# A change to a kernel

A Trainium2 kernel in raw Bass. Each change is traced through the code before it is run; then its result is given, and at the end why.

## The inputs

From the reference program:

~~~python
D_MODEL = 1024
BATCH = 1
SEQ = 256
DEPTH = 2
CHUNK = 64
Q_BLOCK = 128
PLE_DIM = 256
D_FF = 2816
CONV_DIM = 512
CONV_GROUPS = 8
CONV_K = 3
N_HEADS = 8
NOPE_DIM = 128
ROPE_DIM = 64
V_DIM = 128
Q_LORA = 384
KV_LORA = 256
ROPE_THETA = 10000.0
EPS = 1e-6
QK_DIM = NOPE_DIM + ROPE_DIM
ATTN_SCALE = QK_DIM ** -0.5
IN_SPLITS = (CONV_DIM, CONV_DIM, CONV_DIM, Q_LORA, KV_LORA, ROPE_DIM, D_MODEL, D_MODEL)
IN_COLS = sum(IN_SPLITS)
GLA_HEADS = 4
GLA_DK = D_MODEL // 2 // GLA_HEADS
GLA_DV = D_MODEL // GLA_HEADS
GLA_GATE_RANK = 16
GLA_TAU = 16.0
GLA_CHUNK = 64
NSA_HEADS = 16
NSA_GROUPS = 4
NSA_HPG = NSA_HEADS // NSA_GROUPS
NSA_HEAD_DIM = D_MODEL // NSA_HEADS
CMP_BLOCK = 32
CMP_STRIDE = 16
CMP_HIDDEN = 256
SLC_BLOCK = 64
SLC_TOP_N = 16
WINDOW = 512
ROPE_THETA_2 = 500000.0
ROT_DIM = NSA_HEAD_DIM // 4
N_EXPERTS = 16
N_EXPERT_GROUPS = 4
EXPERTS_PER_GROUP = N_EXPERTS // N_EXPERT_GROUPS
TOP_K = 2
D_FF_EXPERT = D_MODEL // 4
DN_ALPHA = (2 * DEPTH) ** 0.25
def setup_inputs(seed=0):
    out = dict(first_inputs(seed))
    for name, value in second_inputs(seed + 1).items():
        if name != "x":
            out[name + "_2"] = value
    return out
def setup_inputs(seed=0):
    import zlib
    import numpy as np
    out = dict(_drawn_inputs(seed))
    spreads = {}
    factors = {'nsa_cmp_pe_2': 2.721}
    for name, (base, spread) in spreads.items():
        noise = np.random.default_rng([zlib.crc32(name.encode()), seed]).standard_normal(out[name].shape)
        drawn = base * np.exp(spread * noise) if base else spread * noise
        out[name] = __import__('jax').numpy.asarray(drawn.astype(out[name].dtype))
    for name, factor in factors.items():
        out[name] = (out[name] * factor).astype(out[name].dtype)
    return out
~~~

## The kernel

This version passes the check below. Parts that the changes do not touch are left out, as marked.

~~~python
import math
from contextlib import ExitStack, contextmanager
import numpy as np
import concourse.bass as bass
from concourse import mybir
F32 = mybir.dt.float32
F32R = mybir.dt.float32r
BF16 = mybir.dt.bfloat16
I32 = mybir.dt.int32
ALU = mybir.AluOpType
ACT = mybir.ActivationFunctionType
AX = mybir.AxisListType
P = 128
T = 256
TT = T // P
D = 1024
KD = D // P
DEPTH = 2
DFF = 2816
CONV = 512
QL, KVL, ROPE, NOPE, VD, NH = 384, 256, 64, 128, 128, 8
# ... lines 22 to 24 left out
EPS, LN_EPS = 1e-6, 1e-5
GH, GDK, GDV, GRANK, GTAU = 4, 128, 256, 16, 16.0
NHEADS, NG, HPG, DH = 16, 4, 4, 64
# ... lines 28 to 31 left out
NE, EG = 16, 4
# ... lines 33 to 121 left out
    seen = end[None, None, :] <= pos[:, :, None]
# ... lines 123 to 232 left out
    def more(self, sem, n=1, tag=""):
        key = sem.name + tag
        self.count[key] = self.count.get(key, 0) + n
        return self.at(sem, tag)
    def at(self, sem, tag=""):
# ... lines 238 to 246 left out
        before = dict(self.count)
# ... lines 248 to 255 left out
def two_blocks(nc, per_trip, stream, consts, masks, smalls, x_in, p_in, pos_in, out):
    n_units = stream.shape[0]
    with ExitStack() as ctx:
        def sb(name, shape, dt=F32):
            return ctx.enter_context(nc.sbuf_tensor(name, shape, dt))
        def sem(name):
            return ctx.enter_context(nc.semaphore(name))
# ... lines 263 to 285 left out
        y_hi, y_lo = y_both[:, 0], y_both[:, 1]
# ... lines 287 to 289 left out
        psa = ctx.enter_context(nc.psum_tensor("psa", [P, 4, 512], F32))
        psd = ctx.enter_context(nc.psum_tensor("psd", [P, 4, 512], F32))
# ... lines 292 to 297 left out
        def view(at, *shape):
            n = math.prod(shape)
            v = arena[:, at:at + n]
            if len(shape) == 1:
                return v
            names = "abcd"[:len(shape)]
            return v.rearrange(f"p ({' '.join(names)}) -> p {' '.join(names)}",
                               **{c: s for c, s in zip(names, shape)})
# ... lines 306 to 314 left out
        ident, ones = const("ident"), const("ones")
# ... lines 316 to 375 left out
        token_h, token_l = (t[:].rearrange("p k t -> p (k t)").rearrange("p (a d) -> p a d", a=TT)
                            for t in (y_hi, y_lo))
# ... lines 378 to 385 left out
        tok_rstd, tok_shift = stats[:, 52:54], stats[:, 54:56]
        rms_by_token = stats[:, 56:58]
        turn_psd = [psd_of(b) for b in range(4)]
        turn_rest = [psd_of(2), psd_of(3), psa_of(1), psa_of(3)]
        nsa_q = view(0, KD, T)
        nsa_ks = view(2048, 2, 2, T)
# ... lines 392 to 399 stand in the diff
        nsa_vc = view(14336, 2, 2, P)
        nsa_hid_rows = view(11264, 2, CHID)
# ... lines 402 to 409 stand in the diff
        nsa_kc = view(15728, 2, 2, 16)
# ... lines 411 to 417 stand in the diff
        pool_ready = sem("pool_ready")
        raw_full = [sem(f"raw_full{s}") for s in range(SLOTS + 3)]
        raw_rest = [sem(f"raw_rest{s}") for s in range(SLOTS)]
        hi_done = sem("hi_done")
        lo_done = sem("lo_done")
        unit_done = sem("unit_done")
# ... lines 424 to 438 left out
        xh_ready = sem("xh_ready")
# ... lines 440 to 442 left out
        exp_done = sem("exp_done")
        p_ready = sem("p_ready")
        t_done = sem("t_done")
        pt_ready = sem("pt_ready")
        pv_done = sem("pv_done")
        o_done = sem("o_done")
# ... lines 449 to 453 left out
        pt_copied = sem("pt_copied")
        for_act = sem("for_act")
        for_pe = sem("for_pe")
        act_out = sem("act_out")
        pe_out = sem("pe_out")
        pe_to_act = sem("pe_to_act")
# ... lines 460 to 466 stand in the diff
        h_scaled, r_scaled = sem("h_scaled"), sem("r_scaled")
        z_done = sem("z_done")
        moments_known = sem("moments_known")
        tok_rstd_ready = sem("tok_rstd_ready")
        shift_ready = sem("shift_ready")
        first_normal, second_normal = sem("first_normal"), sem("second_normal")
# ... lines 473 to 563 left out
        def _(pool):
# ... lines 565 to 581 left out
            pool.tensor_copy(ident_bf[:], ident).then_inc(pool_ready, 1)
# ... lines 583 to 587 left out
            for padded in (nsa_hidr, nsa_vc, nsa_kc, nsa_rows, nsa_ks, nsa_kw):
# ... lines 589 to 591 left out
            pool.tensor_tensor(x32[:], nsa_q, const("cosk").unsqueeze(1).broadcast_to([P, KD, T]),
                               ALU.mult).then_inc(queries_by_cos, 1)
            for kind in range(2):
                pool.wait_ge(keys_copied, kind + 1)
                pool.tensor_tensor(x32[:, 2 * kind:2 * kind + 2, :], nsa_k32[:, kind],
                                   const("cosk").unsqueeze(1).broadcast_to([P, 2, T]),
                                   ALU.mult).then_inc(keys_by_cos, 1)
# ... lines 599 to 609 stand in the diff
            seen = Seen("act", per_trip)
            seen.more(unit_done, SLOTS, "result")
            ring = [0]
            def step(ins):
                ins.then_inc(act_step, 1)
                act.wait_ge(act_step, seen.more(act_step))
            moe_ring = []
            def split_hi():
                s = ring[0] % SLOTS
                ring[0] += 1
                if moe_ring:
# ... lines 621 to 623 left out
                    act.activation(w_hi[:, s, :], raws[r], ACT.Copy).then_inc(hi_done, 2)
# ... lines 625 to 627 left out
                act.activation(w_hi[:, s, UNIT_HALVES[0]], raw[:, s, UNIT_HALVES[0]], ACT.Copy).then_inc(hi_done, 1)
                act.wait_ge(raw_rest[s], seen.more(raw_rest[s], 16))
                act.activation(w_hi[:, s, UNIT_HALVES[1]], raw[:, s, UNIT_HALVES[1]], ACT.Copy).then_inc(hi_done, 1)
            def split_x(pieces, src, hi, to=0):
                for a, b in pieces:
                    act.wait_ge(x32_ready, seen.more(x32_ready))
                    act.activation(hi[:, to + a:to + b, :], src[:, a:b, :], ACT.Copy).then_inc(xh_ready, 1)
            def operand_piece(j, gains, hi):
                act.wait_ge(norm_in, seen.more(norm_in))
                for k in (2 * j, 2 * j + 1):
                    ins = act.activation(hi[:, k, :], h[:, k, :], ACT.Copy, scale=gains[:, k:k + 1])
                ins.then_inc(xh_ready, 1)
# ... lines 640 to 656 left out
            def inverse_root(mean_square, features=D, eps=EPS):
# ... lines 658 to 660 left out
                act.activation(rstd[:], rstd[:], ACT.Exp, scale=-0.5).then_inc(rstd_ready, 1)
            def token_norm(i, z, banks, split=False):
# ... lines 663 to 665 left out
                act.activation(tok_rstd, tok_rstd, ACT.Exp, scale=-0.5).then_inc(tok_rstd_ready, 1)
                act.wait_ge(shift_ready, seen.more(shift_ready))
                for tt in range(TT):
                    act.activation(normal(tt, 1), z(tt, 1), ACT.Identity, scale=tok_rstd[:, tt:tt + 1],
                                   bias=tok_shift[:, tt:tt + 1]).then_inc(second_normal, 1)
# ... lines 671 to 682 left out
                def high(j):
                    lo, hi = PIECES[j]
                    act.activation(x_hi[:, lo:hi, :], h[:, lo:hi, :], ACT.Copy).then_inc(xh_ready, 1)
# ... lines 686 to 701 left out
            def feed_forward(gains, to):
# ... lines 703 to 705 left out
                for i in range(FF_TRIPS):
                    acc = hidden_banks(i)
                    act.wait_ge(unit_done, seen.more(unit_done, tag="result"))
                    act.activation(act_gate[:], acc[:, 0:2, T:2 * T], ACT.Copy).then_inc(low_copied, 1)
# ... lines 710 to 713 left out
                    act.activation(side[:, 0, :], acc[:, 2, T:2 * T], ACT.Copy).then_inc(low_copied, 1)
                    act.wait_ge(unit_done, seen.more(unit_done, tag="result"))
                    act.activation(side[:, 1, :], acc[:, 3, T:2 * T], ACT.Copy).then_inc(low_copied, 1)
                    split_hi()
                    act.wait_ge(side_ready, seen.more(side_ready))
                    act.activation(hid_both[:, 2 * i:2 * i + 2, 0, :], side[:], ACT.Copy).then_inc(hid_hi, 1)
# ... lines 720 to 728 left out
            def moe(last):
                def tokens_hi(half):
                    for tt in range(TT):
                        act.wait_ge(token_out, seen.more(token_out))
                        act.activation(token_h[:, tt, 512 * half:512 * half + 512], token_banks[2 * half + tt],
                                       ACT.Copy).then_inc(token_hi, 1)
                def slots(j):
                    act.wait_ge(gathered, seen.more(gathered))
                    act.activation(slots_of[0][:, :, 2 * j:2 * j + 2, :],
                                   psd_of(j).rearrange("p (k b s) -> p b k s", k=2, s=P), ACT.Copy).then_inc(slots_hi, 1)
# ... lines 739 to 742 left out
                def hidden_hi(n):
                    act.wait_ge(moe_turned, seen.more(moe_turned))
                    act.activation(hid_h[:, n % 2], psa[:, 2 + n % 2, 0:SIDE].rearrange("p (k s) -> p k s", k=2),
                                   ACT.Copy).then_inc(moe_hid_hi, 1)
                def out_hi(b):
                    for half in range(2):
# ... lines 749 to 752 left out
                        act.activation(y_h[:, b, 512 * half:512 * half + 512], psd[:, 2 * b + half, :],
                                       ACT.Copy).then_inc(moe_out_hi, 1)
# ... lines 755 to 762 left out
                for n in range(TILES):
# ... lines 764 to 767 left out
                    if n == 0:
                        act.wait_ge(one_hot_turned, seen.more(one_hot_turned))
                        act.activation(one_hot_t, psa[:, 3, :].rearrange("p (b t) -> p b t", b=TT),
                                       ACT.Copy).then_inc(one_hot_copied, 1)
# ... lines 772 to 779 left out
            def attention(items, scale, probs, probs_t):
                act.preload_act_table(ACT.Exp)
                for t in range(items + 4):
                    if 0 <= t - 2 < items:
                        act.wait_ge(t_done, seen.more(t_done))
                        act.activation(probs_t[t % 2], psd[:, t % 2, 0:384], ACT.Copy).then_inc(pt_ready, 1)
                    if t < items:
                        act.wait_ge(nmax_ready, seen.more(nmax_ready))
                        b = 8 * (t % 4)
                        act.activation(probs[:, t % 3, 0:P], psa[:, (t + 2) % 4, 0:P], ACT.Exp,
                                       bias=stats[:, b + 2:b + 3], scale=scale, accum_out=stats[:, b + 4:b + 5])
                        act.activation(probs[:, t % 3, P:384], psa[:, (t + 2) % 4, P:384], ACT.Exp,
                                       bias=stats[:, b + 3:b + 4], scale=scale,
                                       accum_out=stats[:, b + 5:b + 6]).then_inc(exp_done, 1)
                    if 0 <= t - 4:
                        i = t - 4
                        act.wait_ge(pv_done, seen.more(pv_done))
                        act.activation(y_hi[:, i, :], psd[:, 2 + i % 2, 0:T], ACT.Copy).then_inc(xh_ready, 1)
# ... lines 798 to 801 left out
            for l in range(DEPTH):
# ... lines 803 to 817 left out
                act.activation(rstd_low[:], rstd_low[:], ACT.Exp, scale=-0.5).then_inc(rstd_ready, 1)
# ... lines 819 to 829 left out
                units(2, lambda j: act.activation(q_n[:, 4 * j:4 * j + 4, :], four(j), ACT.Copy).then_inc(act_evac, 1))
                units(1, lambda j: act.activation(keys_n, psd[:].rearrange("p a (b t) -> p (a b) t", b=2),
                                                  ACT.Copy).then_inc(act_evac, 1))
# ... lines 833 to 838 left out
                act.activation(x_hi[:, 6:8, :], p_all[:, bass.ds(l * 2, 2), :], ACT.Copy).then_inc(act_out, 1)
                feed_forward(gain("ple"), y_hi)
                units(2, lambda j: act.activation(g_mla[:, 4 * j:4 * j + 4, :], four(j), ACT.Copy).then_inc(gate_out, 1))
# ... lines 842 to 865 left out
            act.activation(gla_t, gla_t, ACT.Ln, bias=1.0).then_inc(act_out, 1)
# ... lines 867 to 870 left out
            act.activation(gla_kend, gla_t, ACT.Exp, scale=1.0 / GTAU).then_inc(act_out, 1)
# ... lines 872 to 881 left out
            step(act.activation(gla_rs, psd[:, 0:2, :].rearrange("p a (b t) -> p (a b) t", b=2), ACT.Ln,
                                bias=LN_EPS, scale=1.0 / GDV))
            act.activation(gla_rs, gla_rs, ACT.Exp, scale=-0.5).then_inc(rstd_ready, 1)
# ... lines 885 to 893 left out
            for a in range(2):
                units(1)
                act.wait_ge(x32_ready, seen.more(x32_ready))
                for i0 in (0, 8):
                    act.activation(by_block(y_hi, a)[:, i0:i0 + 8, 0:60].rearrange("p i (c g) -> p i c g", g=NG),
                                   block_tokens(a, i0), ACT.Copy)
                act.activation(by_block(y_hi, a)[:, :, 60:62], pe_both, ACT.Copy).then_inc(xh_ready, 1)
# ... lines 901 to 908 left out
            act.preload_act_table(ACT.Exp)
            act.wait_ge(for_act, seen.more(for_act))
            act.activation(nsa_p, nsa_s, ACT.Exp).then_inc(act_out, 1)
            units(1)
            split_hi()
            act.wait_ge(unit_done, seen.more(unit_done, tag="result"))
            for tt in range(TT):
                ins = act.activation(nsa_v[:, :, tt],
                                     psa[:, tt, :].rearrange("p (b g d) -> p b g d", b=2, g=NG), ACT.Copy)
            ins.then_inc(evac, 1)
# ... lines 919 to 943 stand in the diff
            moe(last=True)
            token_norm(3, scattered, turn_rest)
        @block.vector
        def _(dve):
            seen = Seen("dve", per_trip)
            seen.more(unit_done, SLOTS, "result")
            ring = [0]
            def step(ins):
                ins.then_inc(dve_step, 1)
                dve.wait_ge(dve_step, seen.more(dve_step))
            def mark(signal):
                dve.drain().then_inc(signal, 1)
            def settle():
                dve.drain()
            moe_ring = []
            def split_lo():
                s = ring[0] % SLOTS
                ring[0] += 1
                if moe_ring:
                    r = moe_ring.pop(0)
                    dve.wait_ge(hi_done, seen.more(hi_done, 2))
                    dve.tensor_tensor(w_lo[:, s, :], raws[r], w_hi[:, s, :], ALU.subtract).then_inc(lo_done, 2)
                    return
                for c in UNIT_HALVES:
                    dve.wait_ge(hi_done, seen.more(hi_done))
                    dve.tensor_tensor(w_lo[:, s, c], raw[:, s, c], w_hi[:, s, c], ALU.subtract).then_inc(lo_done, 1)
            def split_lo_half(half):
                s, c = ring[0] % SLOTS, UNIT_HALVES[half]
                dve.wait_ge(hi_done, seen.more(hi_done))
                dve.tensor_tensor(w_lo[:, s, c], raw[:, s, c], w_hi[:, s, c], ALU.subtract).then_inc(lo_done, 1)
                ring[0] += half
            def split_x(pieces, src, hi, lo, to=0):
                for a, b in pieces:
                    dve.wait_ge(xh_ready, seen.more(xh_ready))
                    dve.tensor_tensor(lo[:, to + a:to + b, :], src[:, a:b, :], hi[:, to + a:to + b, :],
                                      ALU.subtract).then_inc(x_ready, 1)
            def operand_lo(j, gains, to):
                dve.wait_ge(xh_ready, seen.more(xh_ready))
# ... lines 982 to 986 left out
            def fold_squares():
                dve.wait_ge(sq_ready, seen.more(sq_ready))
                step(dve.tensor_tensor(x32[:, 0:4, :], x32[:, 0:4, :], x32[:, 4:8, :], ALU.add))
                dve.tensor_tensor(x32[:, 0:2, :], x32[:, 0:2, :], x32[:, 2:4, :], ALU.add).then_inc(folded, 1)
# ... lines 991 to 997 left out
            def token_norm(i, z, banks, chunks, split=False):
# ... lines 999 to 1005 left out
                for tt in range(TT):
                    dve.tensor_scalar(normal(tt, 0), z(tt, 0), tok_mv[:, tt, 0:1], tok_rstd[:, tt:tt + 1],
                                      ALU.subtract, ALU.mult).then_inc(first_normal, 1)
# ... lines 1009 to 1038 left out
            def fold_halves():
                dve.tensor_tensor(x32[:, 0:2, :], x32[:, 0:2, :], x32[:, 4:6, :], ALU.add).then_inc(folded, 1)
            def feed_forward(gains, to):
# ... lines 1042 to 1044 left out
                for i in range(FF_TRIPS):
# ... lines 1046 to 1061 left out
                    dve.tensor_tensor(hid_both[:, k, 1, :], side[:], hid_both[:, k, 0, :], ALU.subtract).then_inc(hid_ready, 1)
# ... lines 1063 to 1092 left out
            def attention(items, scale, probs):
                for t in range(items + 5):
                    if 0 <= t - 5:
                        i = t - 5
                        dve.wait_ge(xh_ready, seen.more(xh_ready))
                        dve.tensor_tensor(y_lo[:, i, :], psd[:, 2 + i % 2, 0:T], y_hi[:, i, :],
                                          ALU.subtract).then_inc(o_done, 1)
# ... lines 1100 to 1106 left out
                    if 0 <= t - 1 < items:
                        u = t - 1
                        b = 8 * (u % 4)
                        dve.wait_ge(exp_done, seen.more(exp_done))
# ... lines 1111 to 1113 left out
                        dve.tensor_scalar(pu[:, P:384], pu[:, P:384], stats[:, b + 7:b + 8], None,
                                          ALU.mult).then_inc(p_ready, 1)
# ... lines 1116 to 1126 left out
            for l in range(DEPTH):
# ... lines 1128 to 1133 left out
                def low(j):
# ... lines 1135 to 1226 left out
                def merge(j):
                    m = merged[:, 2 * j:2 * j + 2, :]
                    step(dve.tensor_tensor(side[:], pair(j), g_mla[:, 2 * j:2 * j + 2, :], ALU.mult))
                    dve.tensor_tensor(m, m, side[:], ALU.add).then_inc(x32_ready, 1)
# ... lines 1231 to 1307 left out
            dve.tensor_tensor(gla_t.rearrange(by_chunk, c=CHUNK),
                              b_c[:, :, CHUNK - 1:CHUNK].broadcast_to([P, n_c, CHUNK]), b_c,
                              ALU.subtract).then_inc(for_act, 1)
# ... lines 1311 to 1392 left out
            def moe(last):
# ... lines 1394 to 1402 left out
                def slots(j):
                    dve.wait_ge(slots_hi, seen.more(slots_hi))
                    ks = slice(2 * j, 2 * j + 2)
                    dve.tensor_tensor(slots_of[1][:, :, ks, :], psd_of(j).rearrange("p (k b s) -> p b k s", k=2, s=P),
                                      slots_of[0][:, :, ks, :].bitcast(F32), ALU.subtract).then_inc(slots_lo, 1)
# ... lines 1408 to 1412 left out
                def hidden_lo(n):
                    dve.wait_ge(moe_hid_hi, seen.more(moe_hid_hi))
                    dve.tensor_tensor(hid_l[:, n % 2], psa[:, 2 + n % 2, 0:SIDE].rearrange("p (k s) -> p k s", k=2),
                                      hid_h[:, n % 2].bitcast(F32), ALU.subtract).then_inc(moe_hid_lo, 1)
                def out_lo(b):
                    for half in range(2):
                        c = slice(512 * half, 512 * half + 512)
                        dve.wait_ge(moe_out_hi, seen.more(moe_out_hi))
                        dve.tensor_tensor(y_l[:, b, c], psd[:, 2 * b + half, :], y_h[:, b, c].bitcast(F32),
                                          ALU.subtract).then_inc(moe_out_lo, 1)
                moe_ring.extend(moe_raws(ring[0] % SLOTS)[3:])
                dve.wait_ge(scores_ready, seen.more(scores_ready))
                bias = small("b_router").unsqueeze(1).broadcast_to([P, TT, NE])
# ... lines 1426 to 1432 left out
                dve.tensor_tensor_scan(r_upto, const("carry"), r_win, 0.0, ALU.mult, ALU.add).then_inc(counted, 1)
# ... lines 1434 to 1456 left out
                dve.tensor_tensor(r_tmp.rearrange(by_token, a=TT), r_sel.rearrange(by_token, a=TT),
                                  r_den.unsqueeze(2).broadcast_to([P, TT, NE]), ALU.mult).then_inc(gates_ready, 1)
# ... lines 1459 to 1485 left out
            def shifted(kind):
                dst = nsa_c32[:, kind].rearrange("p (q s) t -> p q s t", s=2)
                src = pair(kind)
                low, high = slice(0, DH), slice(DH, P)
# ... lines 1490 to 1496 left out
            def block_low(a):
                dve.wait_ge(xh_ready, seen.more(xh_ready))
# ... lines 1499 to 1502 left out
                dve.tensor_tensor(by_block(y_lo, a)[:, :, 60:62], pe_both, by_block(y_hi, a)[:, :, 60:62],
                                  ALU.subtract).then_inc(x_ready, 1)
# ... lines 1505 to 1528 left out
            g_c = nsa_gates.rearrange("p a (h r) -> p a h r", r=3)
            top, total, share, seen_gate = (nsa_st[:, i, :] for i in range(4))
# ... lines 1531 to 1538 left out
            dve.tensor_tensor(nsa_hid, hid[:, :, 0:60], stats[:, 32:36].unsqueeze(2).broadcast_to([P, 4, 60]),
                              ALU.add).then_inc(for_act, 1)
# ... lines 1541 to 1560 left out
            for j in range(2):
                for s in range(2):
                    r = slice(32 * (2 * j + s), 32 * (2 * j + s) + 32)
                    dve.tensor_copy(nsa_vc[r, :, j, DH * s:DH * s + DH],
                                    psd[r, 2, 0:NG * DH].rearrange("p (q s d) -> p q s d", q=2, s=2)[:, :, s, :])
            def rope_keys(kind, dst, products):
                keys, tmp = nsa_k32[:, kind], x32[:, 2 * kind:2 * kind + 2, :]
                dve.wait_ge(keys_by_cos, kind + 1)
                step(dve.tensor_tensor(keys, products, const("sink").unsqueeze(1).broadcast_to([P, 2, T]), ALU.mult))
                for half in range(2):
                    r = slice(half * DH, (half + 1) * DH)
                    dve.tensor_tensor(dst[r, :, half, :], keys[r], tmp[r], ALU.add)
            dve.wait_ge(pe_out, seen.more(pe_out, 3))
            cm = const("cmask").rearrange("p (a c) -> p a c", a=TT)[:, :, 0:16].unsqueeze(2)
            step(dve.tensor_tensor(nsa_s, psd[:, 0, :].rearrange("p (a h c) -> p a h c", a=TT, c=16),
                                   cm.broadcast_to([P, TT, NHEADS, 16]), ALU.add))
            rows_s = nsa_s.rearrange("p a h c -> p (a h) c")
            rows_p = nsa_p.rearrange("p a h c -> p (a h) c")
            nrow = TT * NHEADS
            step(dve.tensor_reduce(top, rows_s, AX.X, ALU.max))
            dve.tensor_tensor(rows_s, rows_s, top.unsqueeze(2).broadcast_to([P, nrow, 16]),
                              ALU.subtract).then_inc(for_act, 1)
            rope_keys(0, nsa_ks, pair(3))
            dve.wait_ge(act_out, seen.more(act_out))
            step(dve.tensor_reduce(total, rows_p, AX.X, ALU.add))
            step(dve.reciprocal(share, total))
            step(dve.tensor_tensor(share, share, seen_gate, ALU.mult))
            dve.tensor_tensor(nsa_rows.rearrange("p a h c -> p (a h) c")[:, :, 0:16], rows_p,
                              share.unsqueeze(2).broadcast_to([P, nrow, 16]), ALU.mult).then_inc(for_pe, 1)
            rope_keys(1, nsa_kw, pair(2))
            mark(for_pe)
            mark(arena_free)
# ... lines 1593 to 1630 stand in the diff
            split_lo()
            moe(last=True)
            token_norm(3, scattered, turn_rest, 2)
        @block.tensor
        def _(pe):
            seen = Seen("pe", per_trip)
            seen.more(lo_done, 2 * SLOTS)
# ... lines 1638 to 1644 left out
            def settle(leave=0):
                while len(pending) > leave:
                    signal = pending.pop(0)
                    pe.wait_ge(signal, seen.more(signal))
            def product(out, w, x, first, last, weights_move=False):
                (wh, wl), (xh, xl) = w, x
                for n, (a, b) in enumerate(((wh, xh), (wh, xl), (wl, xh))):
                    lhs, rhs = (b, a) if weights_move else (a, b)
                    ins = pe.matmul(out, lhs, rhs, start=first and n == 0, stop=last and n == 2,
                                    skip_group_check=True)
                return ins
            def parts(s, a, b):
# ... lines 1657 to 1710 left out
            def out_projection(first_wait=(), ready=x_ready, late_residual=False):
                for j in range(4):
                    s = take()
                    if j == 3 and late_residual:
                        projected_residual(3)
                    for tt in range(TT):
                        t0 = slice(tt * P, tt * P + P)
                        for k in range(KD):
                            if j == 0 and tt == 0 and k in first_wait:
                                pe.wait_ge(ready, seen.more(ready))
                            ins = product(psa[:, j, tt * T:tt * T + T], parts(s, k * SIDE, k * SIDE + SIDE),
                                          (y_hi[:, k, t0], y_lo[:, k, t0]), False, k == KD - 1, True)
                    ins.then_inc(unit_done, 1)
# ... lines 1724 to 1733 left out
            def feed_forward(operand=x):
                def gate_up(acc, part, waits=()):
                    def block(j, ks):
# ... lines 1737 to 1740 left out
                        for k in ks:
                            _, lo = parts(s, (2 * k + j) * P, (2 * k + j + 1) * P)
                            ins = pe.matmul(out[:, 0:T], lo, operand[0][:, k, :], start=False, stop=k == KD - 1,
                                            skip_group_check=True)
# ... lines 1745 to 1770 left out
                for u in range(FF_TRIPS):
                    s = take()
                    first, after = PER_UNIT * u, PER_UNIT * u + PER_UNIT
                    for b in range(first // HB, (after - 1) // HB + 1):
                        out = output_bank(b)
                        here = range(max(first, b * HB), min(after, b * HB + HB))
                        for place in here:
# ... lines 1778 to 1783 left out
                            pe.matmul(out, parts(s, at * P, at * P + P)[0], hid_both[:, k], start=k == 0, stop=False,
                                      skip_group_check=True)
# ... lines 1786 to 1796 left out
            def moe():
# ... lines 1798 to 1826 left out
                for k in range(KD):
                    if k == KD // 2:
                        pe.wait_ge(tokens_known, seen.more(tokens_known))
                    for tt in range(TT):
                        for i in range(2):
                            ins = pe.matmul(psd[:, k // 2, (k % 2) * T:(k % 2) * T + T], token[i][:, tt, k * P:k * P + P],
                                            one_hot[:, tt, :], start=tt == 0 and i == 0, stop=tt == 1 and i == 1,
                                            skip_group_check=True)
# ... lines 1835 to 1865 left out
                def scatter(piece, blocks):
                    half, tt = piece // 2, piece % 2
                    for b in blocks:
                        for y_part in (y_h, y_l):
                            ins = pe.matmul(scatter_banks[piece], one_hot_t[:, b, tt * P:tt * P + P],
                                            y_part[:, b, 512 * half:512 * half + 512],
                                            start=b == 0 and y_part is y_h, stop=b == 1 and y_part is y_l,
                                            skip_group_check=True)
# ... lines 1874 to 1878 left out
                for half in range(2):
                    pe.matmul(psd[:, 2 + half, 0:16], zero[:, 0:P], zero[:, 0:16], start=True, stop=False,
                              skip_group_check=True)
                pe.wait_ge(gates_ready, seen.more(gates_ready))
                for b in range(TT):
                    for tt in range(TT):
                        ins = pe.matmul(psa[:, 2, b * NE:b * NE + NE], one_hot_f[:, tt, b * P:b * P + P],
                                        r_tmp[:, tt * NE:tt * NE + NE], start=b == 0 and tt == 0, stop=tt == 1,
                                        skip_group_check=True)
# ... lines 1888 to 1922 left out
            def attention(items, mask, scores, lhs_v, probs, probs_t, meanwhile):
                def score(t):
                    out = psa[:, (t + 2) % 4, 0:384]
                    diagonal(out, mask)
                    for tt in range(TT):
                        keys = P * (tt + 1)
# ... lines 1929 to 1938 left out
                def weigh(t):
                    pe.wait_ge(pt_ready, seen.more(pt_ready))
                    if t >= 2:
                        pe.wait_ge(o_done, seen.more(o_done))
                    out = psd[:, 2 + t % 2, 0:T]
                    v0, v1 = lhs_v(t)
                    pe.matmul(out, v0, probs_t[t % 2][:, 0:T], start=True, stop=False, skip_group_check=True)
                    pe.matmul(out[:, P:T], v1, probs_t[t % 2][:, T:384], start=False, stop=True,
                              skip_group_check=True).then_inc(pv_done, 1)
# ... lines 1948 to 1962 left out
            for l in range(DEPTH):
# ... lines 1964 to 2014 left out
                dense(2, KD, 2, y, signal=None, first_wait=(KD - 2, KD - 1), ready=o_done)
# ... lines 2016 to 2093 left out
            for i in range(GH):
                for dv in range(2):
                    v0 = i * GDV + dv * P
                    for tt in range(TT):
                        pe.matmul(psa[:, i, dv * T + tt * P:dv * T + tt * P + P], gla_v[:, tt, v0:v0 + P],
                                  gla_scores[:, 2 * i + tt, :], start=dv == 0 and tt == 0, stop=False,
                                  skip_group_check=True)
# ... lines 2101 to 2197 left out
            settle()
# ... lines 2199 to 2201 left out
            for tt in range(TT):
                for j in range(KD):
                    c = tt * T + 32 * j
                    ins = pe.matmul(psd[:, 0, c:c + 32], nsa_q[:, j, tt * P:tt * P + P],
                                    nsa_kc[:, j // 4].rearrange("p a c -> p (a c)"),
                                    start=True, stop=True, skip_group_check=True)
            ins.then_inc(pe_out, 1)
            for m in range(2):
                s = take()
                for k in range(4):
                    kt = 4 * m + k
                    for tt in range(TT):
                        t0 = slice(tt * P, tt * P + P)
                        ins = product(psa[:, tt, :], parts(s, 512 * k, 512 * k + 512),
# ... lines 2216 to 2218 left out
            pe.wait_ge(for_pe, seen.more(for_pe))
            for gr in range(NG):
                for tt in range(TT):
                    ins = pe.transpose(psd[:, 2 + gr // 2, (gr % 2) * T + tt * P:(gr % 2) * T + tt * P + P],
                                       nsa_rows[:, tt, 4 * gr:4 * gr + 4, :].rearrange("p a c -> p (a c)"), ident)
            ins.then_inc(pe_to_act, 1)
            settle()
# ... lines 2226 to 2232 stand in the diff
                    ins = pe.matmul(out[:, P * tt:P * tt + keys], nsa_q[:, i, tt * P:tt * P + P],
                                    (nsa_ks, nsa_kw)[branch][:, i // 4, side_of, 0:keys], start=False, stop=tt == 1,
# ... lines 2235 to 2287 stand in the diff
def kernel(**inputs):
    import concourse.bacc as bacc
    from concourse.bass_utils import run_bass_kernel_spmd
    a = {name: np.asarray(v) for name, v in inputs.items()}
    def by_feature(m):
        return np.ascontiguousarray(rows(np.ascontiguousarray(m.T)))
    arrays = {
# ... lines 2295 to 2299 left out
        "p_in": np.concatenate([by_feature(a["p"][l, 0]) for l in range(DEPTH)], 1),
        "pos_in": np.ascontiguousarray(np.broadcast_to(a["positions"][0][None], (P, T))),
    }
    def program(per_trip):
        nc = bacc.Bacc("TRN2", target_bir_lowering=False, num_devices=1)
        aps = [nc.dram_tensor(n, v.shape, mybir.dt.from_np(v.dtype), kind="ExternalInput").ap()
               for n, v in arrays.items()]
# ... lines 2307 to 2315 left out
~~~

## The check

Each version is built for the chip and then run in the instruction-level simulator with its race detector on. The run must end, and the outputs must be finite and agree with the reference within bounds. A version can fail by a data race, a semaphore race, a deadlock, NaN or inf, wrong values, a read of memory that it has not written, or a refusal by the build. The simulator fills memory that was never written with NaN and refuses most reads of bytes that still belong to an earlier tile. The race detector takes semaphore waits and drains, with what follows from them, as order. Queue order serves between TensorE's matmuls and transposes, except in the row-tile case below; on another engine it does not order a compute instruction's write after an earlier compute instruction's read, whatever the distance. It also counts as data races, when nothing orders them, two engines on one PSUM bank and 32-partition quadrant, reads included; two matmuls from different row tiles of one tiling mode into one bank and quadrant; and two Pool instructions in which different Q7 cores both read or both write the same 16 partitions, the cores being counted from each operand's start partition. A wait on an engine's compute instruction covers its earlier compute instructions. Most reads of SBUF or PSUM bytes last written under another tensor's name are refused, padding included.

## Change 1, to the kernel above

~~~diff
--- before.py
+++ after.py
@@ -392,8 +392,6 @@
         nsa_kw = view(3072, 2, 2, T)
         nsa_rows = view(4096, TT, NHEADS, 32)
         nsa_v = view(6144, 2, TT, NG, DH)
-        nsa_parts = view(7168, 2, 2 * T)
-        nsa_sum = view(8192, 2, T)
         nsa_k32 = view(9216, 2, 2, T)
         nsa_c32 = view(11264, 2, NG, T)
         nsa_hidr = view(13312, 2, NG, P)
@@ -402,8 +400,8 @@
         nsa_s = view(12288, TT, NHEADS, 16)
         nsa_p = view(12800, TT, NHEADS, 16)
         nsa_pt = view(11264, NG, T)
-        nsa_probs = view(12288, 3, 384)
-        nsa_probs_t = [view(13440 + 384 * i, 384) for i in range(2)]
+        nsa_probs = view(7168, 4, 384)
+        nsa_probs_t = view(12288, 4, 384)
         nsa_hid = view(15360, 4, 60)
         nsa_kcm = view(15600, 64)
         nsa_kct = view(15664, 64)
@@ -411,7 +409,7 @@
         nsa_gates = view(15984, TT, 48)
         nsa_st = view(16080, 4, 32)
         nsa_top = view(16208, 4, 2)
-        nsa_den, nsa_share = view(16216, 2, 8), view(16232, 2, 8)
+        nsa_den, nsa_share = view(16216, 4, 2), view(16224, 4, 2)
         stream_in = sem("stream_in")
         inputs_in = sem("inputs_in")
         consts_in = sem("consts_in")
@@ -460,7 +458,7 @@
         dve_step = sem("dve_step")
         act_step = sem("act_step")
         heads_read = sem("heads_read")
-        parts_ready, summed, o_summed = sem("parts_ready"), sem("summed"), sem("o_summed")
+        share_ready, o_summed = sem("share_ready"), sem("o_summed")
         odd_pt_ready = sem("odd_pt_ready")
         act_evac = sem("act_evac")
         low_copied, first_half = sem("low_copied"), sem("first_half")
@@ -599,11 +597,11 @@
             pool.wait_ge(arena_free, 3)
             pool.iota(slot_ids, [[1, T]], base=0, channel_multiplier=0,
                       allow_small_or_imprecise_dtypes=True).then_inc(ids_ready, 1)
-            for i in range(KD):
-                pool.wait_ge(parts_ready, i + 1)
-                parts = nsa_parts[:, i % 2].rearrange("p (x b d) -> p x b d", b=2, d=DH)
-                pool.tensor_tensor(nsa_sum[:, i % 2].rearrange("p (x d) -> p x d", d=DH), parts[:, :, 0, :],
-                                   parts[:, :, 1, :], ALU.add).then_inc(summed, 1)
+            for t in range(2 * NHEADS):
+                pool.wait_ge(share_ready, t + 1)
+                for part, share in ((slice(0, P), nsa_share[:, t % 4, 0:1]), (slice(P, 384), nsa_share[:, t % 4, 1:2])):
+                    ins = pool.tensor_scalar(nsa_probs[:, t % 4, part], nsa_probs[:, t % 4, part], share, None, ALU.mult)
+                ins.then_inc(p_ready, 1)
             copy_runs(1)
         @block.scalar
         def _(act):
@@ -919,25 +917,22 @@
             act.wait_ge(pe_to_act, seen.more(pe_to_act))
             act.activation(nsa_pt, four(1, psd), ACT.Copy).then_inc(pt_copied, 1)
             items = 2 * NHEADS
-            for t in range(items + 7):
-                if 0 <= t - 2 < items:
+            for t in range(items + 5):
+                if 0 <= t - 3 < items:
                     turn_of_t = seen.more(t_done)
-                    if t % 2 == 0:
+                    if (t - 3) % 2 == 0:
                         act.wait_ge(t_done, turn_of_t)
-                        act.activation(nsa_probs_t[0], psd[:, 0, 0:384], ACT.Copy).then_inc(pt_ready, 1)
+                        act.activation(nsa_probs_t[:, (t - 3) % 4], psd[:, 0, 0:384], ACT.Copy).then_inc(pt_ready, 1)
                 if t < items:
-                    i, branch, side_of = t // 4, t % 4 // 2, t % 2
-                    c = 2 * side_of + branch
                     act.wait_ge(nmax_ready, seen.more(nmax_ready))
-                    act.activation(nsa_probs[:, t % 3, 0:P], psa[:, t % 3, 0:P], ACT.Exp,
-                                   bias=nsa_top[:, t % 4, 0:1], accum_out=nsa_den[:, i % 2, c:c + 1])
-                    act.activation(nsa_probs[:, t % 3, P:384], psa[:, t % 3, P:384], ACT.Exp,
-                                   bias=nsa_top[:, t % 4, 1:2],
-                                   accum_out=nsa_den[:, i % 2, 4 + c:5 + c]).then_inc(exp_done, 1)
-                if t >= 10 and (t - 10) % 4 == 0:
-                    i = (t - 10) // 4
+                    act.activation(nsa_probs[:, t % 4, 0:P], psa[:, t % 4, 0:P], ACT.Exp,
+                                   bias=nsa_top[:, t % 4, 0:1], accum_out=nsa_den[:, t % 4, 0:1])
+                    act.activation(nsa_probs[:, t % 4, P:384], psa[:, t % 4, P:384], ACT.Exp,
+                                   bias=nsa_top[:, t % 4, 1:2], accum_out=nsa_den[:, t % 4, 1:2]).then_inc(exp_done, 1)
+                if t >= 8 and t % 4 == 0:
+                    i = (t - 8) // 4
                     act.wait_ge(o_summed, seen.more(o_summed))
-                    act.activation(y_hi[:, i, :], psa[:, 3, 0:T], ACT.Copy).then_inc(xh_ready, 1)
+                    act.activation(y_hi[:, i, :], psd[:, 2 + i % 2, 0:T], ACT.Copy).then_inc(xh_ready, 1)
             units(4)
             token_norm(2, projected, turn_psd)
             split_hi()
@@ -1593,38 +1588,30 @@
             units(1, None)
             seen.more(unit_done, tag="result")
             items = 2 * NHEADS
-            seen.more(pv_done, DEPTH * NH)
             seen.more(t_done, DEPTH * NH)
-            for t in range(items + 8):
-                if t >= 11 and (t - 11) % 4 == 0:
-                    i = (t - 11) // 4
+            for t in range(items + 6):
+                if t >= 9 and t % 4 == 1:
+                    i = (t - 9) // 4
                     dve.wait_ge(xh_ready, seen.more(xh_ready))
-                    dve.tensor_tensor(y_lo[:, i, :], psa[:, 3, 0:T], y_hi[:, i, :], ALU.subtract).then_inc(o_done, 1)
+                    dve.tensor_tensor(y_lo[:, i, :], psd[:, 2 + i % 2, 0:T], y_hi[:, i, :],
+                                      ALU.subtract).then_inc(o_done, 1)
                 if t < items:
                     dve.wait_ge(s_done, seen.more(s_done))
-                    dve.tensor_reduce(nsa_top[:, t % 4, 0:1], psa[:, t % 3, 0:P], AX.X, ALU.max, negate=True)
-                    dve.tensor_reduce(nsa_top[:, t % 4, 1:2], psa[:, t % 3, P:384], AX.X, ALU.max,
+                    dve.tensor_reduce(nsa_top[:, t % 4, 0:1], psa[:, t % 4, 0:P], AX.X, ALU.max, negate=True)
+                    dve.tensor_reduce(nsa_top[:, t % 4, 1:2], psa[:, t % 4, P:384], AX.X, ALU.max,
                                       negate=True).then_inc(nmax_ready, 1)
-                if 0 <= t - 2 < items:
+                if 0 <= t - 1 < items:
+                    u = t - 1
+                    i, branch, side_of = u // 4, u % 4 // 2, u % 2
+                    dve.wait_ge(exp_done, seen.more(exp_done))
+                    step(dve.reciprocal(nsa_share[:, u % 4], nsa_den[:, u % 4]))
+                    dve.tensor_tensor(nsa_share[:, u % 4], nsa_share[:, u % 4], g_c[:, :, 2 * i + side_of, 1 + branch],
+                                      ALU.mult).then_inc(share_ready, 1)
+                if 0 <= t - 3 < items:
                     turn_of_t = seen.more(t_done)
-                    if t % 2 == 1:
+                    if (t - 3) % 2 == 1:
                         dve.wait_ge(t_done, turn_of_t)
-                        dve.tensor_copy(nsa_probs_t[1], psd[:, 1, 0:384]).then_inc(odd_pt_ready, 1)
-                if t >= 6 and (t - 6) % 4 == 0 and t - 6 < items:
-                    i = (t - 6) // 4
-                    share = nsa_share[:, i % 2]
-                    dve.wait_ge(exp_done, seen.more(exp_done, 4))
-                    step(dve.reciprocal(share, nsa_den[:, i % 2]))
-                    by_part = share.rearrange("p (a s b) -> p a s b", a=TT, s=2)
-                    dve.tensor_tensor(by_part, by_part, g_c[:, :, 2 * i:2 * i + 2, 1:3], ALU.mult)
-                if t >= 7 and (t - 7) % 4 == 0 and t - 7 < items:
-                    i = (t - 7) // 4
-                    settle()
-                    dve.wait_ge(pv_done, seen.more(pv_done))
-                    dve.tensor_tensor(nsa_parts[:, i % 2].rearrange("p (x d) -> p x d", d=DH),
-                                      psd[:, 2 + i % 2, :].rearrange("p (x d) -> p x d", d=DH),
-                                      nsa_share[:, i % 2].unsqueeze(2).broadcast_to([P, 8, DH]),
-                                      ALU.mult).then_inc(parts_ready, 1)
+                        dve.tensor_copy(nsa_probs_t[:, (t - 3) % 4], psd[:, 1, 0:384]).then_inc(odd_pt_ready, 1)
             split_lo()
             units(4, projected_moments)
             token_norm(2, projected, turn_psd, 4)
@@ -2226,7 +2213,7 @@
             pe.wait_ge(for_pe, seen.more(for_pe))
             def nsa_score(t):
                 i, branch, side_of = t // 4, t % 4 // 2, t % 2
-                out = psa[:, t % 3, 0:384]
+                out = psa[:, t % 4, 0:384]
                 diagonal(out, 1)
                 for tt in range(TT):
                     keys = P * (tt + 1)
@@ -2235,53 +2222,42 @@
                                     skip_group_check=True)
                 ins.then_inc(s_done, 1)
             def nsa_turn(t):
-                pe.wait_ge(exp_done, seen.more(exp_done))
+                pe.wait_ge(p_ready, seen.more(p_ready))
                 for i in range(3):
-                    ins = pe.transpose(psd[:, t % 2, P * i:P * i + P], nsa_probs[:, t % 3, P * i:P * i + P], ident)
+                    ins = pe.transpose(psd[:, t % 2, P * i:P * i + P], nsa_probs[:, t % 4, P * i:P * i + P], ident)
                 ins.then_inc(t_done, 1)
             def nsa_weigh(t):
-                i, branch, side_of = t // 4, t % 4 // 2, t % 2
-                if t == 0:
-                    pe.wait_ge(pt_copied, 1)
-                copied = (pt_ready, odd_pt_ready)[t % 2]
-                pe.wait_ge(copied, seen.more(copied))
-                if t % 4 == 0 and i >= 2:
-                    pe.wait_ge(parts_ready, seen.more(parts_ready))
-                turned_p = nsa_probs_t[t % 2]
-                v0, v1 = (nsa_v[:, branch, k, 2 * (i // 4) + side_of, :] for k in range(TT))
-                c = P * side_of + DH * branch
-                low, high = psd[:, 2 + i % 2, c:c + DH], psd[:, 2 + i % 2, T + c:T + c + DH]
-                pe.matmul(low, turned_p[:, 0:P], v0, start=True, stop=True, skip_group_check=True)
-                pe.matmul(high, turned_p[:, P:T], v0, start=True, stop=False, skip_group_check=True)
-                ins = pe.matmul(high, turned_p[:, T:384], v1, start=False, stop=True, skip_group_check=True)
-                if t % 4 == 3:
-                    ins.then_inc(pv_done, 1)
-            def nsa_gather(i):
-                if i >= 1:
-                    pe.wait_ge(o_done, seen.more(o_done))
-                out = psa[:, 3, 0:T]
-                pe.matmul(out, nsa_vc[:, i // 4, i % 2, :], nsa_pt[:, i // 2, :], start=True, stop=False,
-                          skip_group_check=True)
-                pe.wait_ge(summed, seen.more(summed))
-                for tt in range(TT):
-                    ins = pe.matmul(out[:, tt * P:tt * P + P], nsa_sum[:, i % 2, tt * P:tt * P + P], ident,
-                                    start=False, stop=tt == 1, skip_group_check=True)
-                ins.then_inc(o_summed, 1)
+                i, branch = t // 4, t % 4 // 2
+                out = psd[:, 2 + i % 2, 0:T]
+                if branch == 0:
+                    if i == 0:
+                        pe.wait_ge(pt_copied, 1)
+                    if i >= 2:
+                        pe.wait_ge(o_done, seen.more(o_done))
+                    pe.matmul(out, nsa_vc[:, i // 4, i % 2, :], nsa_pt[:, i // 2, :], start=True, stop=False,
+                              skip_group_check=True)
+                pe.wait_ge(pt_ready, seen.more(pt_ready))
+                pe.wait_ge(odd_pt_ready, seen.more(odd_pt_ready))
+                for k in range(TT):
+                    for side_of in range(2):
+                        keys = nsa_probs_t[:, (t + side_of) % 4, (0, T)[k]:(T, 384)[k]]
+                        ins = pe.matmul(out[DH * side_of:DH * side_of + DH, P * k:T],
+                                        nsa_v[:, branch, k, 2 * (i // 4) + side_of, :], keys, start=False,
+                                        stop=branch == 1 and k == 1, skip_group_check=True)
+                if branch == 1:
+                    ins.then_inc(o_summed, 1)
             items = 2 * NHEADS
-            seen.more(exp_done, DEPTH * NH)
-            for t in range(items + 6):
+            for t in range(items + 4):
                 if t < items:
                     nsa_score(t)
-                if 0 <= t - 2 < items:
-                    nsa_turn(t - 2)
                 if 0 <= t - 3 < items:
-                    nsa_weigh(t - 3)
+                    nsa_turn(t - 3)
                 if t == items + 3:
                     for bank in range(3):
                         projected_residual(bank)
-                if t >= 9 and (t - 9) % 4 == 0:
-                    nsa_gather((t - 9) // 4)
-            out_projection((KD - 1,), o_done, late_residual=True)
+                if t >= 5 and t % 2 == 1:
+                    nsa_weigh(t - 5)
+            out_projection((KD - 2, KD - 1), o_done, late_residual=True)
             token_norm(turn_psd)
             moe()
             token_norm(turn_rest)
~~~

### Trace

1. The diff, hunk by hunk.
- Views: `nsa_parts` and `nsa_sum` go. `nsa_probs` becomes four slots at 7168..8704, `nsa_probs_t` four slots at 12288..13824, `nsa_den` 16216..16224 and `nsa_share` 16224..16232.
- Semaphores: `parts_ready` and `summed` go, `share_ready` comes.
- Pool: 32 trips scale `nsa_probs[:, t % 4]` in place and increment `p_ready`.
- ACT: copies of even items move to trip item+3, exp reads psa bank t%4, and `y_hi` is read from psd bank 2+i%2.
- DVE: the maximum reads psa bank t%4, a share is made per item, and odd copies also move to trip item+3.
- PE: scores go to psa t%4, `nsa_turn(t-3)` waits on `p_ready`, and `nsa_weigh` runs on odd trips over a pair of items, accumulating in psd 2+i%2. `nsa_gather` goes.
- `out_projection` waits twice on `o_done`.

2. Space. Probabilities end at 8704, below `nsa_k32` at 9216, and start where `nsa_v` ends (6144+1024=7168). Turned probabilities overlay `nsa_s`, `nsa_p` and half of `nsa_hidr`, and end at 13824, below `nsa_vc` at 14336. The DVE reads of `nsa_p` end before `mark(for_pe)`, and PE waits on `for_pe` before any score. All of these are views of one arena, so no name changes.

3. Arithmetic. Do the turned blocks fit the new products? Blocks 0 and 1 are keys 0..127 for tokens 0..127 and 128..255, and block 2 is keys 128..255 for tokens 128..255. For k=0 the moving operand is 0:256 into columns 0:256; for k=1 it is 256:384 into columns 128:256. The weights are [128,64], so the output is partitions 0..63 or 64..127. The old result was feature row 64·side+d, the same. The gate `g_c[:, :, 2*i+side_of, 1+branch]` has shape [P,2], as `nsa_share[:, u%4]` does. The values agree.

4. Accumulation. The `nsa_vc` product opens the bank with `start=True` over 128 partitions and 256 columns, and later products use `start=False`. The two side products are different column tiles of one row span. The Trainium skill's PSUM page allows different column tiles in one bank and names only different row tiles as a conflict. That closes it.

5. Semaphore counts. PE `o_done`: six waits in `nsa_weigh` (i=2..7) and two in `out_projection` make the eight increments. `odd_pt_ready` and `pt_ready` get 16 increments each for 16 weigh calls (t=5..35, arguments 0..30). DVE still skips 16 old `t_done` and takes `exp_done` one at a time. `p_ready` was raised by DVE in `attention`; the PE waits there are in lines left out, so its base is not checked here.

6. Score banks. `nsa_score(4)` overwrites psa bank 0. PE has by then run `nsa_turn(0)` on trip 3, whose `p_ready` follows `share_ready(0)` and so `exp_done(0)`; that exp follows DVE's maximum through `nmax_ready`. On trip 31, `nsa_turn(27)` on trip 30 does the same for bank 3. Ordered.

7. Slots of `nsa_probs`. exp(4) rewrites slot 0: ACT waited for `t_done` of item 0 on trip 3. exp(5) rewrites slot 1: on trip 5 ACT waits for item 2, which covers turn(1). `nsa_share` slot 1 is rewritten on DVE trip 6, after the trip-4 wait on item 1's `t_done`, which covers Pool's read. `nsa_top` is covered by `exp_done`.

8. Slots of `nsa_probs_t`. ACT copies item 4 into slot 0 after `t_done` of turn(4) on PE trip 7; weigh(0) was issued on trip 5. TensorE's matmuls complete in program order by the Trainium skill's TensorE page, so the old read is over.

9. The psd banks of the transposes: who orders `nsa_turn(t)` after the copy of item t-2? The writer is `pe.transpose(psd[:, t % 2, ...])`; the readers are ACT, `psd[:, 0, 0:384]`, and DVE, `psd[:, 1, 0:384]`. PE learns of those reads directly from `pt_ready` and `odd_pt_ready`, both waited in `nsa_weigh`.
- PE trip 3: turn(0) writes bank 0.
- Trip 4: turn(1) writes bank 1.
- Trip 5: score(5), then turn(2) writes bank 0, and only afterwards weigh(0) waits `pt_ready` for item 0.

10. Can turn(2)'s own wait cover the copy? It waits for `p_ready` of item 2. Pool raises that after `share_ready` 3, which DVE raises on its trip 3 after `exp_done` of item 2. ACT raises that `exp_done` on its trip 2. The copy of item 0 stands on ACT trip 3, later than exp(2). DVE on trips up to 3 waits on nothing from that copy. So the chain stops one ACT trip short. The copy itself waits only for turn(0). Turn(2) may therefore write psd bank 0 while ACT reads it.

11. Is it only the first trip? On trip 7, turn(4) needs the copy of item 2 (ACT trip 5), while `p_ready` of item 4 reaches exp(4) on ACT trip 4. The weigh(2) that waits on that copy comes after turn(4). On trip 31, turn(28) against item 26 (ACT trip 29) reaches only exp(28) on ACT trip 28. The even bank is uncovered throughout, except where another wait happens to help. The odd bank holds: on trip 6, turn(3) follows weigh(0), which waited for the copy of item 1.

12. The old order, for the removed waits: turn(t-2) on trip t followed weigh(t-4) on trip t-1, which waited for the copy of item t-4, the same bank. Pairing the weigh calls moved that wait behind the even turn.

13. Output banks. ACT reads psd 2+i%2 after `o_summed`, DVE after `xh_ready`, and PE reopens that bank at i+2 after `o_done`. `pt_copied` protects the first use. No cycle: weigh(2) on PE trip 7 needs ACT trip 5 and DVE trip 6, while ACT first waits for `o_summed` on trip 8.

14. Weighing. The values, spaces and output banks hold as printed. The fault is the missing order between ACT's even copy out of psd bank 0 and the transpose two items later. It is both a write after a read of the same bytes and two engines on one bank and quadrant. No printed wait covers it, so the detector should report a data race at turn(2), before any output can be compared.

Verdict before the run: it fails with a data race (chance of passing: 4 in 100).

### Result

The version failed with a data race.

~~~text
PsumBankConflict: PSUM bank conflict (core 0): PE WRITE(psd) and the earlier Activation READ(psd) both use PSUM bank 4, partitions 0-31, and nothing orders them: the earlier instruction is Activation instruction #1101 and engine PE is only synchronized with Activation instructions through #1100.
Prior Instruction I-3633 : ACT Activation wait:S[t_done]>=17 out=[dt.float32@arena_49_set+12288:[[16384, 128], [1, 384]]] in=[dt.float32@psd_set:[[2048, 128], [1, 384]], 0, 1, 0] func=ActivationFunctionType.Copy  update:S[pt_ready]++1
Current Instruction I-18835 :  PE Matmult wait:S[p_ready]>=19 out=[dt.float32@psd_set:[[2048, 128], [1, 128]]] in=[dt.float32@cst_set:[[1495, 128], [1, 128]], dt.float32@arena_49_set+7936:[[16384, 128], [1, 128]]] start_tensor_calc=True stop_tensor_calc=True is_transpose=True tile_size=(128, 128) tile_position=(0, 0) 
~~~

## Trying a fix

Step 10 found it: the prior instruction is ACT's copy of item 0 (`t_done` 17) out of bank 4, psd bank 0, and the current one is turn(2), waiting only for `p_ready` 19, the third past 16. This repair puts the copy's wait before that turn.

~~~diff
--- before.py
+++ after.py
@@ -2251,6 +2251,4 @@
                 if t < items:
                     nsa_score(t)
-                if 0 <= t - 3 < items:
-                    nsa_turn(t - 3)
                 if t == items + 3:
                     for bank in range(3):
@@ -2258,4 +2256,6 @@
                 if t >= 5 and t % 2 == 1:
                     nsa_weigh(t - 5)
+                if 0 <= t - 3 < items:
+                    nsa_turn(t - 3)
             out_projection((KD - 2, KD - 1), o_done, late_residual=True)
             token_norm(turn_psd)
~~~

On each odd trip `nsa_weigh(t - 5)` now waits for the copies of items t-5 and t-4 before turn(t-3) writes bank 0, and the next turn inherits the odd copy's wait. Those copies need only turns from earlier PE trips, so no cycle appears, and no count changes. Slot reuse and the residual's place before the last weigh stay. The remaining risk is a hidden fault in left-out users of the moved arena views. Chance of passing: 88 in 100.

The patched version passed the check.

The pass confirms that the reordered calls build, end and agree with the reference, the sums and slots included; the patched version was not run on a chip. It cures the fault, since the wait for the even copy now precedes the turn. It gives up an overlap: on odd trips from 5 to 33 the turn also stands behind the odd copy's wait and the weigh products, and where those reopen an output bank, behind `o_done`.

## Why change 1 failed

The rule, from the Trainium skill's PSUM page, is that two engines on one bank and quadrant need an order, reads included. Before the change, the weigh of item t-2 stood on the trip before `nsa_turn(t)` and held that wait. The page reports an error status and wrong read data for such overlaps on trn2, so a chip is exposed when the two overlap. That was not run.

The trace in hindsight. The verdict before the run was right, and steps 9 and 10 decided it. Recounted and holding: 16 weigh calls, 8 `o_done` waits, the copy of item 2 on ACT trip 5, and turn(28) against item 26's copy on ACT trip 29. Step 5 left the base of `p_ready` open because its lines are left out; the message's 19 for item 2 gives 16. The patched version bears out, for the checker, what steps 4, 6, 7, 8 and 13 concluded. Step 11's races on later trips were not reached by the failing run, and the reordered calls cover them as well.

To carry over. When consumer calls are moved or batched, check for each PSUM bank whether the evacuation wait inside the consumer, or another wait that covers the same read, still comes before the next write of that bank. Where the calls run only on some trips, as on every second trip here, check each kind of trip.
